# A change to a kernel

A Trainium2 kernel in raw Bass. Each change is traced through the code before it is run; then its result is given, and at the end why.

## The inputs

From the reference program:

~~~python
D_MODEL = 1024
BATCH = 1
SEQ = 1024
DEPTH = 1
DEC_BATCH = 8
DEC_SEQ = 4
PAST_LEN = 1024
PAGE_SIZE = 128
HEAD_DIM = 64
MIX_W = D_MODEL
N_HEADS = MIX_W // HEAD_DIM
H_FOX = N_HEADS // 2
H_NSA = N_HEADS - H_FOX
NSA_KV = 2
NSA_GH = H_NSA // NSA_KV
FOX_W = H_FOX * HEAD_DIM
NSA_W = H_NSA * HEAD_DIM
KV_W = NSA_KV * HEAD_DIM
CMP_LEN = 32
CMP_STRIDE = 16
CMP_HID = 4 * HEAD_DIM
SEL_LEN = 64
N_SELECT = 16
WINDOW = 512
Q_BLOCK = 128
N_BUCKETS = 32
MAX_DISTANCE = 128
D_FF = ((8 * D_MODEL // 3 + 127) // 128) * 128
CONV_W = 3
FORGET_BIAS = 4.0
IN_COLS = 3 * FOX_W + H_FOX + NSA_W + 6 * KV_W + 3 * H_NSA
EPS = 1e-6
NEG = -1e30
TINY = 1e-30
FORCE_SCORE = 1e4
SCALE = HEAD_DIM ** -0.5
kernel_name = 'hymba_fox_nsa_convffn_step'
_drawn_inputs = setup_inputs
def setup_inputs(seed: int = 0) -> dict:
    key = jax.random.key(seed)
    ks = jax.random.split(key, 24)
    n_pages = PAST_LEN // PAGE_SIZE
    n_used = DEC_BATCH * n_pages
    n_pool = n_used + max(1, n_used // 4)
    w_buf = min(WINDOW, PAST_LEN)
    def nrm(k, shape, s=1.0):
        return s * jax.random.normal(k, shape, jnp.float32)
    page_table = jax.random.permutation(ks[0], n_pool)[:n_used].reshape(DEC_BATCH, n_pages).astype(jnp.int32)
    return {
        'x_prompt': nrm(ks[1], (BATCH, SEQ, D_MODEL)),
        'x_sample': nrm(ks[2], (DEC_BATCH, DEC_SEQ, D_MODEL)),
        'cache_fox_kv': nrm(ks[3], (DEPTH, n_pool, PAGE_SIZE, 2, H_FOX, HEAD_DIM)),
        'cache_fox_logf': jax.nn.log_sigmoid(FORGET_BIAS + nrm(ks[4], (DEPTH, n_pool, PAGE_SIZE, H_FOX))),
        'cache_nsa_kv': nrm(ks[5], (DEPTH, n_pool, PAGE_SIZE, 4, NSA_KV, HEAD_DIM)),
        'state_win_kv': nrm(ks[6], (DEPTH, DEC_BATCH, w_buf, 2, NSA_KV, HEAD_DIM)),
        'state_conv': nrm(ks[7], (DEPTH, DEC_BATCH, CONV_W - 1, D_FF)),
        'page_table': page_table,
        'norm1_g': 1.0 + nrm(ks[8], (DEPTH, D_MODEL), 0.05),
        'w_in': nrm(ks[9], (DEPTH, D_MODEL, IN_COLS), D_MODEL ** -0.5),
        'b_forget': FORGET_BIAS + nrm(ks[10], (DEPTH, H_FOX), 0.1),
        'cmp_pos': nrm(ks[11], (DEPTH, 2, CMP_LEN, HEAD_DIM), 0.1),
        'cmp_w1': nrm(ks[12], (DEPTH, 2, CMP_LEN * HEAD_DIM, CMP_HID), (CMP_LEN * HEAD_DIM) ** -0.5),
        'cmp_b1': nrm(ks[13], (DEPTH, 2, CMP_HID), 0.01),
        'cmp_w2': nrm(ks[14], (DEPTH, 2, CMP_HID, HEAD_DIM), CMP_HID ** -0.5),
        'out_norm_g': 1.0 + nrm(ks[15], (DEPTH, MIX_W), 0.05),
        'w_out': nrm(ks[16], (DEPTH, MIX_W, D_MODEL), MIX_W ** -0.5),
        'norm2_g': 1.0 + nrm(ks[17], (DEPTH, D_MODEL), 0.05),
        'w_gu': nrm(ks[18], (DEPTH, D_MODEL, 2 * D_FF), D_MODEL ** -0.5),
        'conv_w': nrm(ks[19], (DEPTH, CONV_W, D_FF), CONV_W ** -0.5),
        'conv_b': nrm(ks[20], (DEPTH, D_FF), 0.01),
        'w_down': nrm(ks[21], (DEPTH, D_FF, D_MODEL), D_FF ** -0.5),
        'rel_bias': nrm(ks[22], (N_BUCKETS, H_NSA), 0.3),
        'final_norm_g': 1.0 + nrm(ks[23], (D_MODEL,), 0.05),
    }
def setup_inputs(seed=0):
    import zlib
    import numpy as np
    out = dict(_drawn_inputs(seed))
    spreads = {}
    factors = {'cmp_b1': 6.128, 'conv_b': 8.0}
    for name, (base, spread) in spreads.items():
        noise = np.random.default_rng([zlib.crc32(name.encode()), seed]).standard_normal(out[name].shape)
        drawn = base * np.exp(spread * noise) if base else spread * noise
        out[name] = jnp.asarray(drawn.astype(out[name].dtype))
    for name, factor in factors.items():
        out[name] = (out[name] * factor).astype(out[name].dtype)
    return out
~~~

## The kernel

This version passes the check below. Parts that the changes do not touch are left out, as marked.

~~~python
import math
from contextlib import ExitStack
import numpy as np
import concourse.bass as bass
from concourse import mybir
F32 = mybir.dt.float32
BF16 = mybir.dt.bfloat16
FR = mybir.dt.float32r
I32 = mybir.dt.int32
ALU = mybir.AluOpType
ACT = mybir.ActivationFunctionType
AX = mybir.AxisListType.X
ds = bass.ds
P = 128
D = 1024
T = 1024
NB, NQ = 8, 4
NS = NB * NQ
TT = T + NS
NT = T // P
KD = D // P
HD = 64
H = 8
G = 2
GH = H // G
HQ = H * NQ
PAGES = 8
NSTR, CLEN = 16, 32
NC = T // NSTR - 1
NSEL = T // HD + 1
WIN = 512
# ... lines 32 to 42 left out
QR = QB * HQ
class Chain:
    def __init__(self, eng, sem):
        self.eng, self.sem, self.done, self.at = eng, sem, 0, 0
    def enter(self, i, per):
        self.at, self.k, self.per = self.done + i * per, 0, per
    def leave(self, n):
        assert self.k == self.per, (self.k, self.per)
        self.done += n * self.per
        self.at, self.k = self.done, 0
# ... lines 53 to 60 left out
class Phase:
# ... lines 62 to 72 left out
    def sb(self, name, shape, dt=F32):
        return self.stack.enter_context(self.nc.sbuf_tensor(name, shape, dt))
    def far(self, name, shape, dt=F32):
        return self.stack.enter_context(self.nc.sbuf_tensor(name, shape, dt, side="right"))
    def ps(self, name, shape, dt=F32):
        return self.stack.enter_context(self.nc.psum_tensor(name, shape, dt))
    def sem(self, name):
        self.sems.append(self.nc.alloc_semaphore(name))
        return self.sems[-1]
# ... lines 82 to 89 left out
def settled(eng, c):
    eng.sem_inc(c.passed, 1)
def front(c):
# ... lines 93 to 109 left out
    with Phase(nc) as ph:
# ... lines 111 to 118 left out
        rows = [ph.far(f"cmp_rows{i}", [P, 4, 4, 2, HD]) for i in range(SB)]
# ... lines 120 to 174 left out
        s_o = ph.sem("cmp_out_products")
# ... lines 176 to 178 left out
        block = ph.block()
        w1_d = d["cmp_w1"][0]
        def load_rows(eng, which, b, odd):
            for s in range(seqs(b)):
# ... lines 183 to 187 left out
                for p in range(odd, PAGES, 2):
                    side = slice((p % 2) * 64, (p % 2) * 64 + 64)
                    src = d["cache_nsa_kv"][0, ds(pages[p], 1)].rearrange("a (n r) w g e -> (a n) r (w g) e", r=2)
# ... lines 191 to 193 left out
        def _(sp):
            def load_w1(n):
                k, half = n // 2, n % 2
# ... lines 197 to 228 left out
                sp.dma_start(d["tb_d"][h, :, :], bass.AP(d["rep_d"].tensor, h * P * 383 + 127, [[382, P], [1, 256]])).then_inc(s_tb, 16)
# ... lines 230 to 238 left out
        def _(pool):
# ... lines 240 to 260 left out
            for n in (1, 3):
                pool.wait_ge(s_wh, n + 1)
                k, half = n // 2, n % 2
# ... lines 264 to 268 left out
        def _(pe):
            def turn(t):
                b, k, s, half = t
                n = number[t]
                if k == 0 and half == 0:
                    pe.wait_ge(s_rows[0][s], 128 * (b + 1))
                    pe.wait_ge(s_rows[1][s], 128 * (b + 1))
                if n >= 2:
                    pe.wait_ge(s_lo, n - 1)
                for g in range(G):
                    for a in range(2):
                        at = g * 256 + a * P
                        part = rows[s][:, 2 * half + a, 2 * k + g, :, :].rearrange("p r e -> p (r e)")
                        ins = pe.transpose(tr[n % 2][:, at:at + P], part, c.ident[:, :])
                ins.then_inc(s_tr, 1)
            def products(m):
                b, k, a = steps[m]
                S = seqs(b)
# ... lines 287 to 320 left out
            def bias():
# ... lines 322 to 325 left out
            def outputs(b):
                S = seqs(b)
# ... lines 328 to 396 left out
        def _(act):
            def round_w1(n):
                k, half = n // 2, n % 2
                act.wait_ge(s_raw[n % 2], 16 * (n // 2 + 1))
                act.activation(w1[0][:, k, 8 * half:8 * half + 8, :], raw[n % 2][:, :, :], ACT.Copy).then_inc(s_wh, 1)
            def round_rows(t):
                b, k, s, half = t
# ... lines 404 to 438 left out
        def _(dve):
            def rest_w1(n):
                k, half = n // 2, n % 2
# ... lines 442 to 444 left out
            def rest_rows(t):
                b, k, s, half = t
# ... lines 447 to 449 left out
            def results(b):
                S = seqs(b)
# ... lines 452 to 511 left out
    at = nc.sbuf_top
# ... lines 513 to 519 left out
    at = end
# ... lines 521 to 523 left out
def project(c):
# ... lines 525 to 563 left out
    with Phase(nc) as ph:
# ... lines 565 to 586 left out
        s_z = ph.sem("z_copied")
# ... lines 588 to 591 left out
        s_o = [ph.sem(f"z_stored{i}") for i in range(3)]
# ... lines 593 to 600 left out
        block = ph.block()
        def width(ci):
            return chunks[ci][2]
        @block.sync
        def _(sp):
# ... lines 606 to 609 left out
            for t in range(4, NR):
                sp.wait_ge(s_xn, t - 3)
                src = d["x_prompt"][0, t * P:(t + 1) * P, :] if t < NT else d["x_sample"].rearrange("b q n -> (b q) n")
# ... lines 613 to 761 left out
        def _(dve):
# ... lines 763 to 790 left out
            def key_copies(n):
                s = ksteps[n]
                ci, t = steps[s]
                if ci >= 4:
                    j, a, m = third(s)
                    dve.wait_ge(s_z, s + 1)
                    hi, lo = (kt[n % 2][w_][:, :, :].rearrange("p a n -> p (a n)")[:, 0:m] for w_ in range(2))
# ... lines 798 to 921 left out
def misc(c, name, rows, a=None, b=None):
    lo, hi = MISC[name]
    return c.misc[0:rows, lo if a is None else lo + a:hi if b is None else lo + b]
def smisc(c, name, rows, a=None, b=None):
    lo, hi = SMISC[name]
# ... lines 927 to 942 left out
def sample_attention(c):
# ... lines 944 to 946 left out
    kinds = ("f", "s", "w")
    event = lambda B, kind: 3 * B + kinds.index(kind)
    with Phase(nc) as ph:
# ... lines 950 to 956 left out
        sel = ph.sb("sel_pages", [P, QB, 4, 2, 256])
        win = ph.sb("window_rows", [P, QB, 4, 256])
# ... lines 959 to 964 left out
        pT = [ph.sb(f"probs_T{i}", [P, PAGES * QR]) for i in range(2)]
        xt = [t[:, :].rearrange("p (g f n) -> p g f n", g=G, f=8) for t in pT]
        pTn = [ph.sb(f"probs_new_T{i}", [QB * NQ, QR]) for i in range(2)]
        sc = ph.sb("scores_cmp", [QR, NC])
# ... lines 969 to 974 left out
        on = ph.sb("o_nsa_wide", [QR, G * HD])
# ... lines 976 to 978 left out
        co = ph.sb("coef_s", [QR, 2, 8])
        tr = [ph.ps(f"tr{i}", [P, 512]) for i in range(2)]
        S = ph.ps("s_ps", [P, 3 * 512])
        C = ph.ps("c_ps", [P, 512])
        O = ph.ps("o_ps", [P, 512])
# ... lines 984 to 992 left out
        s_q = ph.sem("queries_spread")
# ... lines 994 to 1007 left out
        s_va = ph.sem("values")
# ... lines 1009 to 1014 left out
        s_sh = ph.sem("slc_heads")
# ... lines 1016 to 1023 left out
        block = ph.block()
# ... lines 1025 to 1035 left out
        def fox_pages(eng, which, B, k, tile, w, sem):
            v = pages_of(which, B, k)
            for s in range(QB):
                for g in range(2):
                    src = d["cache_fox_kv"][0, ds(v[s][g], 1)].rearrange("a n w h e -> (a n) w (h e)")
# ... lines 1041 to 1071 left out
        def _(pool):
# ... lines 1073 to 1079 left out
            def load_selected(B):
                for a in range(4):
                    v = pages_of(mybir.EngineType.Pool, B, a)
                    for s in range(QB):
                        for g in range(2):
                            src = d["cache_nsa_kv"][0, ds(v[s][g], 1)].rearrange("a (n r) w g e -> (a n) r (w g e)", r=2)
# ... lines 1086 to 1107 left out
        def _(pe):
# ... lines 1109 to 1195 left out
            def nsa_scores(B, kind):
# ... lines 1197 to 1199 left out
                width, keysT, fresh = (T, ksT, c.ks_new) if kind == "s" else (WIN, kwT, c.kw_new)
# ... lines 1201 to 1208 left out
            def turn(B, kind):
                x = event(B, kind)
                pe.wait_ge(s_ex, x + 1)
                for m in range(1 if kind == "w" else 2):
                    n = number[kind, B, m]
                    free(n)
                    for j in range(4):
                        p = 4 * m + j
                        ins = pe.transpose(tr[n % 2][:, j * P:(j + 1) * P], pr[x % 2][:, p * P:(p + 1) * P], c.ident[:, :])
                    ins.then_inc(s_tr, 1)
                pe.wait_ge(s_pn, x + 1)
                pe.transpose(C[0:QB * NQ, 320:320 + QR], prn[x % 2][:, :, :].rearrange("p s q -> p (s q)"), c.ident[:, :]).then_inc(s_tn, 1)
# ... lines 1221 to 1280 left out
            def gates():
# ... lines 1282 to 1333 left out
        def prompt_pieces(tag):
            _, k, half = tag
# ... lines 1336 to 1381 left out
        def _(dve):
# ... lines 1383 to 1452 left out
            def nsa_out(B):
# ... lines 1454 to 1460 left out
                dve.scalar_tensor_tensor(out=on[:, :], in0=M[:, 2 * P:3 * P], scalar=co[:, B, 5:6], in1=on[:, :],
                                         op0=ALU.mult, op1=ALU.add).then_inc(s_nr, 1)
# ... lines 1463 to 1466 left out
                dve.scalar_tensor_tensor(out=ono[:, :], in0=on[:, HD:2 * HD], scalar=smisc(c, "own_group", QR, 1, 2),
                                         in1=ono[:, :], op0=ALU.mult, op1=ALU.add).then_inc(s_no, 1)
            dve.memset(c.qbd[:, :, :, :], 0.0).then_inc(s_q, 1)
            dve.memset(c.qnd[:, :, :], 0.0).then_inc(s_q, 1)
# ... lines 1471 to 1478 left out
            dve.wait_ge(s_q, 2)
            for h in range(H):
                j, s, g = h // 2, h % 2, h // GH
                q_of = lambda k: c.q_smp[s * HD:(s + 1) * HD, k, j, :].rearrange("p (b q) -> p b q", q=NQ)
                dve.tensor_copy(c.qbd[s * HD:(s + 1) * HD, :, j, h * NQ:(h + 1) * NQ], q_of(0)).then_inc(s_q, 1)
                dve.tensor_copy(c.qnd[g * HD:(g + 1) * HD, :, h * NQ:(h + 1) * NQ], q_of(1)).then_inc(s_q, 1)
            dve.wait_ge(s_ln, 16 * NB)
            dve.tensor_tensor_scan(c.cum[0:64, T:T + NQ], c.one[0:64, :].to_broadcast([64, NQ]), lfn[:, :],
                                   c.cum[0:64, T - 1:T], op0=ALU.mult, op1=ALU.add).then_inc(s_q, 1)
# ... lines 1488 to 1498 left out
            dve.tensor_copy(c.vc_p[:, :], M[0:NC, HD:HD + P]).then_inc(s_pv, 1)
# ... lines 1500 to 1522 left out
class AttentionInputs:
    def __init__(self, c, ph):
        kinds = ("fox", "sel", "win")
        self.q = {kind: [ph.sb(f"pa_q_{kind}{u}", [P, T], FR) for u in range(2)] for kind in ("fox", "nsa")}
        self.k = {kind: [[ph.sb(f"pa_k_{kind}{u}{w_}", [P, T], FR) for w_ in range(2)] for u in range(2)] for kind in kinds}
        self.v = {kind: [ph.sb(f"pa_v_{kind}{u}", [P, NT, 2, HD], FR) for u in range(2)] for kind in kinds}
        self.v_raw = [ph.sb(f"pa_v_raw{u}", [P, NT, HD]) for u in range(2)]
        self.s_fl = [ph.sem(f"pa_fox_loaded{u}") for u in range(2)]
        self.s_nl = [ph.sem(f"pa_nsa_q_loaded{u}") for u in range(2)]
        self.s_kl = [ph.sem(f"pa_group_k_loaded{u}") for u in range(2)]
        self.s_fv = [ph.sem(f"pa_fox_v_loaded{u}") for u in range(2)]
        self.s_gv = [ph.sem(f"pa_group_v_loaded{n}") for n in range(4)]
# ... lines 1535 to 1540 stand in the diff
            for r in range(2):
                pool.dma_start(self.k["fox"][u][w_][r * HD:(r + 1) * HD, :], d["kf_d"][w_, ds(h, 1)].rearrange("a e n -> (a e) n")).then_inc(self.s_fl[u], 16)
    def load_nsa(self, pool, d, h, u):
        for w_ in range(2):
# ... lines 1545 to 1550 stand in the diff
        pool.tensor_tensor(dst[:, 0:NT, 1, :], raw[:, :, :], dst[:, 0:NT, 0, :], ALU.subtract).then_inc(sem, 1)
# ... lines 1552 to 1565 stand in the diff
        s_sh = ph.sem("ca_shifted")
        s_e = ph.sem("ca_exps")
        s_t = ph.sem("ca_turned")
        s_c = ph.sem("ca_turned_copied")
        s_o = ph.sem("ca_values")
        s_co = ph.sem("ca_coef_done")
        s_n = ph.sem("ca_out")
# ... lines 1573 to 1580 stand in the diff
                for kind, src in (("sel", "ks_d"), ("win", "kw_d")):
                    for w_ in range(2):
                        for r in range(2):
                            pool.dma_start(pa.k[kind][u][w_][r * HD:(r + 1) * HD, :], d[src][w_, u]).then_inc(pa.s_kl[u], 16)
            for u in range(2):
                pool.wait_ge(pa.s_fv[u], 16)
                pa.split_values(pool, pa.v["fox"][u], pa.v_raw[u], pa.s_vs[u], u + 1)
# ... lines 1588 to 1706 stand in the diff
    jobs = [(u, kind) for u in range(2) for kind in kinds]
    NH = 4
    NJ = len(jobs)
    units = [(i, j, t) for i in range(NH) for j in range(NJ) for t in range(NT)]
    NU = len(units)
    PJ = NT // 2
# ... lines 1713 to 1719 left out
    def slots(s):
        i, j, t = units[s]
        out = []
        for key in range(t, first_tile(s) - 1, -1):
            r = t // 2 * 2 + 1 - key
            out.append((key, NT if jobs[j][1] == "win" and t % 2 == 0 and r == 5 else r))
        return out
    def pair_slots(p):
        seen = dict((slot, key) for s in (2 * p, 2 * p + 1) for key, slot in slots(s))
        return sorted(seen.items())
    chunks = [(s, a, min(4, tiles(s) - a)) for s in range(NU) for a in range(0, tiles(s), 4)]
    of_unit = [[n for n, ch in enumerate(chunks) if ch[0] == s] for s in range(NU)]
    NCK = len(chunks)
# ... lines 1733 to 1740 stand in the diff
        nm = ph.sb("pa_neg_max", [P, NK])
        sm = ph.sb("pa_sums", [P, NK])
        co = ph.sb("pa_coef", [P, NJ * NT])
        S = [ph.ps(f"pa_s{i}", [P, T]) for i in range(2)]
# ... lines 1745 to 1752 stand in the diff
        s_t = ph.sem("pa_turned")
        s_ca = ph.sem("pa_copied_act")
        s_cd = ph.sem("pa_copied_dve")
        s_o = ph.sem("pa_values")
        s_ev = ph.sem("pa_values_copied")
        s_bk = ph.sem("pa_values_turned")
        s_n = ph.sem("pa_out")
        s_co = ph.sem("pa_coef_done")
# ... lines 1761 to 1763 left out
        block = ph.block()
        def fox_free(eng, i, u):
            eng.wait_ge(s_o, i * (NJ * PJ) + (3 * u + 1) * PJ + 1)
            settled(eng, c)
        def nsa_free(eng, i, u):
            eng.wait_ge(s_o, i * (NJ * PJ) + (3 * u + 3) * PJ + 1)
# ... lines 1770 to 1797 stand in the diff
                        pool.tensor_copy(t[:, slot, half, :], c.zero[:, :].to_broadcast([P, P])).then_inc(s_z, 1)
            pool.sem_inc(s_mg, 2)
            pool.sem_inc(s_mc, 1)
            def turn(i, last):
                for j, (u, kind) in enumerate(jobs):
                    h = i + GH * u
                    pool.wait_ge(s_mg, 6 * i + j + 2)
                    pool.wait_ge(s_co, 6 * i + j + 1)
                    settled(pool, c)
                    coef = co[:, j * NT:(j + 1) * NT].rearrange("p (t a) -> p t a", a=1).to_broadcast([P, NT, HD])
                    if kind == "fox":
                        pool.tensor_tensor(c.o[:, :, ds(h * HD, HD)], oj[j % 2][:, :, :], coef, ALU.mult).then_inc(s_mg, 1)
                    else:
                        dst = c.o[:, :, ds(h * HD + D // 2, HD)]
                        pool.tensor_tensor(oj[j % 2][:, :, :], oj[j % 2][:, :, :], coef, ALU.mult).then_inc(s_mc, 1)
                        pool.wait_ge(s_mc, 4 * i + (2 * u + (kind == "win")) + 2)
                        settled(pool, c)
                        pool.tensor_tensor(dst, dst, oj[j % 2][:, :, :], ALU.add).then_inc(s_mg, 1)
# ... lines 1816 to 1820 left out
                    if kind == "sel":
                        pool.wait_ge(pa.s_fv[u], 16 * i + 32)
                        settled(pool, c)
                        pa.split_values(pool, v["fox"][u], pa.v_raw[u], pa.s_vs[u], 2 * i + u + 7)
                    if kind == "win":
                        nsa_free(pool, i, u)
                        pa.load_nsa(pool, d, h + 1, u)
            with pool.Fori(0, 3) as i:
                turn(i, False)
            turn(3, True)
        @block.tensor
        def _(pe):
# ... lines 1833 to 1839 stand in the diff
                n = tiles(s) * P
                if t == 0 and kind == "fox":
                    pe.wait_ge(pa.s_fl[u], 96 * i + 96)
                if t == 0 and kind == "sel":
                    pe.wait_ge(pa.s_nl[u], 32 * i + 32)
                    pe.wait_ge(pa.s_kl[u], 16 * 8)
                pe.wait_ge(s_m, max(0, s - 1) + 1)
                k0 = first_tile(s) * P
                fox = kind == "fox"
# ... lines 1849 to 1858 left out
                ins.then_inc(s_s, 1)
            def turn(n):
                s, a, m = chunks[n]
                if n == of_unit[s][0]:
                    pe.wait_ge(s_e, s + 1)
                if n >= 2:
                    pe.wait_ge(s_cd, n - 1)
                for x, (key, slot) in enumerate(slots(s)[a:a + m]):
                    at = (key - first_tile(s)) * P
                    ins = pe.transpose(PT[n % 2][:, x * P:(x + 1) * P], sc[s % 3][:, at:at + P], c.ident[:, :])
                ins.then_inc(s_t, 1)
            def values(p, begin, end):
                i, j, t = units[2 * p]
                u, kind = jobs[j]
                mine = pair_slots(p)
                n = 2 * len(mine)
# ... lines 1875 to 1880 stand in the diff
                        pe.wait_ge(pa.s_gs, 4)
                    pe.wait_ge(s_n, max(1, p))
                for y in range(begin, end):
                    slot, key = mine[y // 2]
                    ins = pe.matmul(O[p % 2][:, 0:2 * P], v[kind][u][:, key, :, :].rearrange("p w e -> p (w e)"),
                                    pT[p % 2][y % 2][:, slot, :, :].rearrange("p a n -> p (a n)"),
                                    start=y == 0, stop=y == n - 1)
                    if y == n - 1:
                        ins.then_inc(s_o, 1)
# ... lines 1890 to 1898 stand in the diff
                rounds = max(1, len(now[0]) + len(now[1]))
                p = (s - 4) // 2
                live = 0 <= p < NPR
                x = 0
                for side in range(2):
                    if s + side < NU:
                        scores(s + side)
# ... lines 1906 to 1915 left out
        def _(act):
            for s in range(NU + 6):
                if 0 <= s - 1 < NU:
# ... lines 1919 to 1921 left out
                    act.activation(sc[e % 3][:, 0:n], sc[e % 3][:, 0:n], ACT.Exp, bias=nm[:, e % NK:e % NK + 1], scale=-1.0,
                                   accum_out=sm[:, e % NK:e % NK + 1]).then_inc(s_e, 1)
                if s >= 6 and s % 2 == 0 and (s - 6) // 2 < NPR:
                    p = (s - 6) // 2
                    act.wait_ge(s_o, p + 2)
                    act.wait_ge(s_bk, max(0, p - 1) + 1)
                    act.activation(oT[p % 2][:, :], O[p % 2][:, 0:2 * P], ACT.Copy).then_inc(s_ev, 1)
                if 0 <= s - 2 < NU:
                    e = s - 2
                    p = e // 2
                    act.wait_ge(s_o, max(1, p))
                    for n in of_unit[e]:
                        _, a, m = chunks[n]
                        slot = slots(e)[a][1]
                        act.wait_ge(s_t, n + 2)
                        act.activation(pT[p % 2][0][:, slot:slot + m, e % 2, :], PT[n % 2][:, 0:m * P].rearrange("p (m n) -> p m n", n=P),
                                       ACT.Copy).then_inc(s_ca, 1)
        @block.vector
        def _(dve):
# ... lines 1941 to 1947 stand in the diff
                n = tiles(s) * P
                if t == 0 and kind == "fox":
                    dve.wait_ge(s_fb[u], 16 * i + 16)
                if t == 0 and kind == "sel":
                    dve.wait_ge(s_nb[u], 32 * i + 32)
                dve.wait_ge(s_t, of_unit[s - 3][-1] + 2 if s >= 3 else 1)
                dve.wait_ge(s_s, s + 1)
                settled(dve, c)
                row = bias[kind][u][:, 0:n] if kind == "fox" else bias[kind][u][:, width[kind] - n:width[kind]]
                dve.tensor_tensor_reduce(out=sc[s % 3][:, 0:n], in0=S[s % 2][:, 0:n], in1=row, scale=-1.0, scalar=3e38,
                                         op0=ALU.add, op1=ALU.min, accum_out=nm[:, s % NK:s % NK + 1]).then_inc(s_m, 1)
            def output(p):
                s = 2 * p + 1
                i, j, t = units[s]
                u, kind = jobs[j]
# ... lines 1963 to 1969 stand in the diff
                        dve.wait_ge(s_mg, NJ * (i - 1) + j + 3)
                    cj = co[:, j * NT:(j + 1) * NT]
                    ins = dve.reciprocal(cj, sm[:, (s + 1 - NT) % NK:(s + 1 - NT) % NK + NT])
                    if kind != "fox":
                        chain.enter(0, 1)
                        chain(ins)
                        chain.leave(1)
                        h = i + GH * u
                        g0 = h + (H if kind == "sel" else 2 * H)
                        ins = dve.tensor_tensor(cj, cj, c.gates[:, 0:NT, g0:g0 + 1].rearrange("p t a -> p (t a)"), ALU.mult)
                    ins.then_inc(s_co, 1)
            for s in range(NU + 8):
                if s < NU:
                    bias_and_max(s)
                if 0 <= s - 2 < NU:
                    e = s - 2
                    for n in of_unit[e]:
                        _, a, m = chunks[n]
                        slot = slots(e)[a][1]
                        hi, lo = (pT[e // 2 % 2][w_][:, slot:slot + m, e % 2, :] for w_ in range(2))
                        dve.wait_ge(s_ca, n + 1)
                        dve.tensor_tensor(lo, PT[n % 2][:, 0:m * P].rearrange("p (m n) -> p m n", n=P), hi, ALU.subtract).then_inc(s_cd, 1)
                if s >= 7 and s % 2 == 1 and (s - 7) // 2 < NPR:
                    output((s - 7) // 2)
def output_and_norm(c, oT, wo, gate):
# ... lines 1995 to 1997 left out
    with Phase(nc) as ph:
# ... lines 1999 to 2026 left out
        block = ph.block()
# ... lines 2028 to 2034 left out
        def _(sp):
            sp.dma_start(g1[:, :], d["out_norm_g"][0:1, :].to_broadcast([P, D])).then_inc(s_g1, 16)
            for k in range(0, KD, 2):
                sp.dma_start(raw[:, k, :], d["w_out"][0, k * P:(k + 1) * P, :]).then_inc(s_w[k], 16)
            sp.dma_start(x_s[0:NS, :], d["os_d"]).then_inc(s_xs, 16)
            for t, rows in enumerate(ROWS):
                if t >= 3:
                    sp.wait_ge(s_st[t % 3], 16 * (t // 3))
                    sp.wait_ge(s_xn2, t - 2)
                src = d["x_prompt"][0, t * P:(t + 1) * P, :] if t < NT else d["x_sample"].rearrange("b q n -> (b q) n")
                sp.dma_start(x[t % 3][0:rows, :], src).then_inc(s_x[t % 3], 16)
                if t == 0:
                    sp.dma_start(g2[:, :], d["norm2_g"][0:1, :].to_broadcast([P, D])).then_inc(s_g2, 16)
            sp.wait_ge(s_t1, NT)
            gate.load(sp, 0)
# ... lines 2050 to 2141 left out
        def _(dve):
# ... lines 2143 to 2159 left out
            def add(t):
# ... lines 2161 to 2198 left out
        def _(pool):
            for k in range(1, KD, 2):
                pool.dma_start(raw[:, k, :], d["w_out"][0, k * P:(k + 1) * P, :]).then_inc(s_w[k], 16)
            for k in range(0, KD, 2):
                pool.wait_ge(s_wh, k + 1)
                pool.tensor_tensor(wo[1][:, k, :], raw[:, k, :], wo[0][:, k, :], ALU.subtract).then_inc(s_wp, 1)
            for t, rows in enumerate(ROWS):
                pool.wait_ge(s_v, t + 1)
                pool.dma_start(d["x1_d"][t * P:t * P + rows, :], x[t % 3][0:rows, :]).then_inc(s_st[t % 3], 16)
                if t == NT - 1:
                    gate.rest(pool, 0)
            for i in range(3):
                pool.wait_ge(s_st[i], 16 * 3)
# ... lines 2212 to 2237 left out
def gate_up(c, hT, act_T, gate, first, s_first):
    nc, d = c.nc, c.d
    SG = NQ + 2
    with Phase(nc) as ph:
        w, ws, s_w, s_hi, s_lo = gate.w, gate.ws, gate.s_w, gate.s_hi, gate.s_lo
        at = gate.end
# ... lines 2244 to 2266 left out
        s_z = ph.sem("halo_zeroed")
# ... lines 2268 to 2274 left out
        block = ph.block()
        NE = (NF + 3) // 4
        @block.sync
        def _(sp):
            sp.dma_start(cw_rows[0:3 * NF, :], d["conv_w"][0].rearrange("w (f p) -> (w f) p", p=P)).then_inc(s_ld, 16)
            sp.dma_start(cw_rows[3 * NF:4 * NF, :], d["conv_b"][0].rearrange("(f p) -> f p", p=P)).then_inc(s_ld, 16)
            sp.dma_start(rows_io[0:2 * NB, :], d["state_conv"][0].rearrange("b r n -> (b r) n")).then_inc(s_ld, 16)
            with sp.Fori(1, NF) as f:
                for side in range(2):
                    sp.wait_ge(s_lo[side], f)
                    sp.dma_start(w[side][:, :, :], gate.d[:, :, ds(f * P + side * FF, P)]).then_inc(s_w[side], 16)
            sp.dma_start(first[:, :, :], d["w_down"][0, 0:2 * P, 0:D // 2].rearrange("(f p) n -> p f n", p=P)).then_inc(s_first, 16)
# ... lines 2287 to 2402 left out
        def _(pool):
            with pool.Fori(1, NF) as f:
                for side in range(2):
                    pool.wait_ge(s_hi[side], f + 1)
                    pool.tensor_tensor(ws[side][1][:, :, :], w[side][:, :, :], ws[side][0][:, :, :], ALU.subtract).then_inc(s_lo[side], 1)
            pool.wait_ge(s_xc, NE)
            pool.dma_start(d["conv_p"][0, 0], rows_io[0:2, :]).then_inc(s_st, 16)
            pool.dma_start(d["conv_s"][0].rearrange("b r n -> (b r) n"), rows_io[2:2 + 2 * NB, :]).then_inc(s_st, 16)
            pool.wait_ge(s_st, 32)
# ... lines 2412 to 2420 left out
def down(c, act_T, first, s_first):
    nc, d = c.nc, c.d
    HW, HT, HF = D // 2, T // 2, NF // 2
# ... lines 2424 to 2433 left out
    with Phase(nc) as ph:
# ... lines 2435 to 2440 left out
        parts = ph.sb("y_s_parts", [P, 2, HW])
# ... lines 2442 to 2461 left out
        s_z = ph.sem("y_ss_zeroed")
# ... lines 2463 to 2468 left out
        block = ph.block()
# ... lines 2470 to 2606 left out
        def _(dve):
# ... lines 2608 to 2615 left out
            def add(p, i):
# ... lines 2617 to 2676 left out
        def _(pool):
            for s, (p, k) in enumerate(steps):
                if W_POOL[p]:
                    w_loaded(pool, p, k)
                    if s >= 2:
                        pool.wait_ge(s_lo, 2 * (s - 2) + 1)
                    combine(pool, w_sum[s % 2][:, :], w_raw(p, k, 0), w_raw(p, k, 1), PRODUCTS[p][1][1][1]).then_inc(s_sum, 1)
                elif A_POOL[p]:
                    if s >= 2:
                        pool.wait_ge(s_lo, 2 * (s - 2) + 2)
                    combine(pool, a_sum[s % 2][:, :], a_raw(p, k, 0), a_raw(p, k, 1), PRODUCTS[p][0][1][1]).then_inc(s_sum, 1)
# ... lines 2688 to 2697 left out
MISC = {}
SMISC = {}
def constants():
# ... lines 2701 to 2718 left out
    parts, own = {}, {}
# ... lines 2720 to 2734 left out
    for b in range(NB):
        ne[b * H:(b + 1) * H, b] = -(np.arange(H)[:, None] == np.arange(HQ)[None, :] // NQ).astype(np.float32)
    own["neg_head"] = ne.reshape(P, NB * HQ)
    seen = np.ones((P, NT, H), np.float32)
    seen[0:CLEN - 1, 0] = 0
    parts["seen"] = seen.reshape(P, NT * H)
    own["causal_new"] = np.where(np.arange(NQ)[None, :] > query[:, None], np.float32(NEG), np.float32(0))
    spread = np.zeros((P, 2, P), np.float32)
# ... lines 2743 to 2749 stand in the diff
        MISC[k] = (at, at + v.shape[1])
        at += v.shape[1]
    c["c_misc"] = np.concatenate(list(parts.values()), axis=1).astype(np.float32)
    at = 0
    for k, v in own.items():
        SMISC[k] = (at, at + v.shape[1])
        at += v.shape[1]
    c["c_smisc"] = np.concatenate(list(own.values()), axis=1).astype(np.float32)
    return c
def build(nc, d):
    c = Ctx(nc, d)
    with Phase(nc) as top, nc.allow_non_contiguous_dma(reason="small tables of single elements"):
        c.passed = top.sem("passed")
        c.ident = top.sb("ident", [P, P])
        c.ident16 = top.sb("ident16", [P, P], BF16)
        c.causal16 = top.sb("causal16", [P, P], BF16)
        c.one = top.sb("one", [P, 1])
        c.zero = top.sb("zero", [P, 1])
        with Phase(nc) as mix:
            c.cb = mix.sb("cb", [P, H, 119])
            c.misc = mix.sb("misc", [P, d["c_misc"].shape[1]])
            c.gates = mix.sb("gates", [P, 9, 24])
# ... lines 2772 to 2805 left out
            with Phase(nc) as inputs:
                pa = AttentionInputs(c, inputs)
# ... lines 2808 to 2810 left out
            oT = late.far("o_T_hi", [P, KD, TT], FR), late.far("o_T_lo", [P, KD, TT], FR)
# ... lines 2812 to 2853 left out
~~~

## The check

Each version is built for the chip and then run in the instruction-level simulator with its race detector on. The run must end, and the outputs must be finite and agree with the reference within bounds. A version can fail by a data race, a semaphore race, a deadlock, NaN or inf, wrong values, a read of memory that it has not written, or a refusal by the build. The simulator fills memory that was never written with NaN and refuses most reads of bytes that still belong to an earlier tile.

## Change 1, to the kernel above

~~~diff
--- before.py
+++ after.py
@@ -1535,6 +1535,11 @@
         self.s_vh = ph.sem("pa_v_rounded")
         self.s_vs = [ph.sem(f"pa_fox_v_split{u}") for u in range(2)]
         self.s_gs = ph.sem("pa_group_v_split")
+        self.width = {"fox": T, "sel": T, "win": WIN + P}
+        self.bias = {kind: [ph.sb(f"pa_bias_{kind}{i}", [P, self.width[kind]]) for i in range(2)] for kind in kinds}
+        self.s_fb = [ph.sem(f"pa_fox_bias_loaded{u}") for u in range(2)]
+        self.s_nb = [ph.sem(f"pa_nsa_bias_loaded{u}") for u in range(2)]
+        self.s_bz = ph.sem("pa_bias_filled")
     def load_fox(self, pool, d, h, u):
         for w_ in range(2):
             pool.dma_start(self.q["fox"][u][w_ * HD:(w_ + 1) * HD, :], d["qfs_d"][w_, ds(h, 1)].rearrange("a e n -> (a e) n")).then_inc(self.s_fl[u], 16)
@@ -1545,6 +1550,12 @@
             pool.dma_start(self.q["nsa"][u][w_ * HD:(w_ + 1) * HD, :], d["qns_d"][w_, ds(h, 1)].rearrange("a e n -> (a e) n")).then_inc(self.s_nl[u], 16)
     def load_fox_values(self, sp, d, h, u):
         sp.dma_start(self.v_raw[u][:, :, :], d["fox_kv_p"][0, 0, :, 1, ds(h, 1), :].rearrange("(t p) a e -> p t (a e)", p=P)).then_inc(self.s_fv[u], 16)
+    def load_fox_bias(self, sp, d, h, u):
+        sp.dma_start(self.bias["fox"][u][:, :], d["nc_d"][ds(h, 1), :].to_broadcast([P, T])).then_inc(self.s_fb[u], 16)
+    def load_nsa_bias(self, sp, d, h, u):
+        for kind in ("sel", "win"):
+            sp.dma_start(self.bias[kind][u][:, self.width[kind] - 256:self.width[kind]],
+                         d["tb_d"][ds(h, 1)].rearrange("a p n -> (a p) n")).then_inc(self.s_nb[u], 16)
     def split_values(self, pool, dst, raw, sem, at):
         pool.tensor_copy(dst[:, 0:NT, 0, :], raw[:, :, :]).then_inc(self.s_vh, 1)
         pool.wait_ge(self.s_vh, at)
@@ -1552,14 +1563,14 @@
 def compressed_attention(c, pa):
     nc, d = c.nc, c.d
     with Phase(nc) as ph:
-        q = [ph.sb(f"ca_q{i}", [P, GH, P]) for i in range(2)]
+        q = ph.sb("ca_q", [P, GH, T])
         sc = [ph.sb(f"ca_scores{i}", [P, H, NC]) for i in range(2)]
         pT = [ph.sb(f"ca_probs_T{i}", [NC, H, P]) for i in range(2)]
         g_raw = [ph.sb(f"pa_group_v_raw{n}", [P, NT, HD]) for n in range(2)]
         mx = ph.sb("ca_max", [P, 2, H])
-        co = ph.sb("ca_coef", [P, 2, H])
-        S = [ph.ps(f"ca_s{i}", [P, G, 512]) for i in range(2)]
-        T_ = ph.ps("ca_t", [P, H, P])
+        co = ph.sb("ca_coef", [P, NT, H])
+        S = [ph.ps(f"ca_s{i}", [P, 512]) for i in range(2)]
+        T_ = [ph.ps(f"ca_t{i}", [P, H, P]) for i in range(2)]
         O = [ph.ps(f"ca_o{i}", [P, H, HD]) for i in range(2)]
         s_q = [ph.sem(f"ca_q_loaded{i}") for i in range(2)]
         s_s = ph.sem("ca_scored")
@@ -1573,8 +1584,32 @@
         s_ch = ph.sem("ca_chain")
         block = ph.block()
         group = [(kind, u) for u in range(2) for kind in ("sel", "win")]
+        halves = [slice(i * T // 2, (i + 1) * T // 2) for i in range(2)]
+        @block.sync
+        def _(sp):
+            for i, half in enumerate(halves):
+                for g in range(G):
+                    sp.dma_start(q[g * HD:(g + 1) * HD, :, half],
+                                 d["qn_d"][g * GH:(g + 1) * GH, :, half].rearrange("h e n -> e h n")).then_inc(s_q[i], 16)
+            sp.wait_ge(s_q[1], 32)
+            for u in range(2):
+                pa.load_fox_bias(sp, d, GH * u, u)
+                pa.load_fox_values(sp, d, GH * u, u)
+            for n, (kind, u) in enumerate(group):
+                if n >= 2:
+                    sp.wait_ge(pa.s_gs, n - 1)
+                src = d["nsa_kv_p"][0, 0, :, 3, u, :] if kind == "sel" else d["vw_d"][:, u * HD:(u + 1) * HD]
+                sp.dma_start(g_raw[n % 2][:, :, :], src.rearrange("(t p) e -> p t e", p=P)).then_inc(pa.s_gv[n], 16)
+            for u in range(2):
+                pa.load_nsa_bias(sp, d, GH * u, u)
         @block.gpsimd
         def _(pool):
+            for u in range(2):
+                pool.memset(pa.bias["sel"][u][:, 0:T - 256], 0.0).then_inc(pa.s_bz, 1)
+                pool.memset(pa.bias["win"][u][:, P:WIN + P - 256], 0.0)
+                pool.tensor_copy(pa.bias["win"][u][:, 0:P], misc(c, "wmask", P)).then_inc(pa.s_bz, 1)
+            pool.wait_ge(s_q[0], 32)
+            pool.wait_ge(s_q[1], 32)
             for u in range(2):
                 pa.load_fox(pool, d, GH * u, u)
                 pa.load_nsa(pool, d, GH * u, u)
@@ -1588,119 +1623,89 @@
             for n, (kind, u) in enumerate(group):
                 pool.wait_ge(pa.s_gv[n], 16)
                 pa.split_values(pool, pa.v[kind][u], g_raw[n % 2], pa.s_gs, n + 3)
-        U = 4
-        NTURN = NT // U
-        @block.sync
-        def _(sp):
-            sp.sem_inc(s_s, 2)
-            with sp.Fori(0, NTURN) as i:
-                for u in range(U):
-                    t = U * i + u
-                    sp.wait_ge(s_s, t + 1)
-                    for g in range(G):
-                        sp.dma_start(q[u % 2][g * HD:(g + 1) * HD, :, :],
-                                     d["qn_d"][g * GH:(g + 1) * GH, :, ds(t * P, P)].rearrange("h e n -> e h n")).then_inc(s_q[u % 2], 16)
-            for u in range(2):
-                pa.load_fox_values(sp, d, GH * u, u)
-            for n, (kind, u) in enumerate(group):
-                if n >= 2:
-                    sp.wait_ge(pa.s_gs, n - 1)
-                src = d["nsa_kv_p"][0, 0, :, 3, u, :] if kind == "sel" else d["vw_d"][:, u * HD:(u + 1) * HD]
-                sp.dma_start(g_raw[n % 2][:, :, :], src.rearrange("(t p) e -> p t e", p=P)).then_inc(pa.s_gv[n], 16)
         @block.tensor
         def _(pe):
-            pe.sem_inc(s_t, 2)
-            pe.sem_inc(s_o, 2)
-            with pe.Fori(0, NTURN) as i:
-                def scores(u):
-                    t = U * i + u
-                    pe.wait_ge(s_q[u % 2], 32 * (U // 2) * i + 32 * (u // 2 + 1))
-                    pe.wait_ge(s_sh, t + 1)
-                    for h in range(H):
-                        rows = slice(h // GH * HD, (h // GH + 1) * HD)
-                        ins = pe.matmul(S[u % 2][:, h // GH, h % GH * NC:(h % GH + 1) * NC], q[u % 2][rows, h % GH, :], c.kc_p[rows, :],
-                                        start=True, stop=True)
-                    ins.then_inc(s_s, 1)
-                def turn(u):
-                    t = U * i + u
-                    pe.wait_ge(s_e, t + 1)
-                    pe.wait_ge(s_c, t + 1)
-                    settled(pe, c)
-                    for h in range(H):
-                        ins = pe.transpose(T_[0:NC, h, :], sc[u % 2][:, h, :], c.ident[:, :])
-                    ins.then_inc(s_t, 1)
-                def values(u):
-                    t = U * i + u
-                    pe.wait_ge(s_c, t + 2)
-                    pe.wait_ge(s_n, t + 1)
-                    for h in range(H):
-                        g = h // GH
-                        ins = pe.matmul(O[u % 2][:, h, :], pT[u % 2][:, h, :], c.vc_p[:, g * HD:(g + 1) * HD], start=True, stop=True)
-                    ins.then_inc(s_o, 1)
-                for x in range(U + 2):
-                    if x < U:
-                        scores(x)
-                    if 0 <= x - 1 < U:
-                        turn(x - 1)
-                    if 0 <= x - 2 < U:
-                        values(x - 2)
+            def scores(t):
+                if t % (NT // 2) == 0:
+                    pe.wait_ge(s_q[t // (NT // 2)], 32)
+                if t >= 2:
+                    pe.wait_ge(s_sh, t - 1)
+                for h in range(H):
+                    rows = slice(h // GH * HD, (h // GH + 1) * HD)
+                    ins = pe.matmul(S[t % 2][:, h * NC:(h + 1) * NC], q[rows, h % GH, t * P:(t + 1) * P], c.kc_p[rows, :],
+                                    start=True, stop=True)
+                ins.then_inc(s_s, 1)
+            def turn(t):
+                pe.wait_ge(s_e, t + 1)
+                if t >= 2:
+                    pe.wait_ge(s_c, t - 1)
+                for h in range(H):
+                    ins = pe.transpose(T_[t % 2][0:NC, h, :], sc[t % 2][:, h, :], c.ident[:, :])
+                ins.then_inc(s_t, 1)
+            def values(t):
+                pe.wait_ge(s_c, t + 1)
+                if t >= 2:
+                    pe.wait_ge(s_n, t - 1)
+                for h in range(H):
+                    g = h // GH
+                    ins = pe.matmul(O[t % 2][:, h, :], pT[t % 2][:, h, :], c.vc_p[:, g * HD:(g + 1) * HD], start=True, stop=True)
+                ins.then_inc(s_o, 1)
+            for x in range(NT + 2):
+                if x < NT:
+                    scores(x)
+                if 0 <= x - 2 < NT:
+                    values(x - 2)
+                if 0 <= x - 1 < NT:
+                    turn(x - 1)
         @block.scalar
         def _(act):
-            act.sem_inc(s_c, 1)
-            with act.Fori(0, NTURN) as i:
-                for x in range(U + 1):
-                    if x < U:
-                        act.wait_ge(s_sh, U * i + x + 3)
-                        act.activation(sc[x % 2][:, :, :], sc[x % 2][:, :, :], ACT.Exp).then_inc(s_e, 1)
-                    if x >= 1:
-                        u = x - 1
-                        act.wait_ge(s_t, U * i + u + 3)
-                        act.wait_ge(s_o, U * i + u + 1)
-                        act.activation(pT[u % 2][:, :, :], T_[0:NC, :, :], ACT.Copy).then_inc(s_c, 1)
+            for x in range(NT + 1):
+                if 0 <= x - 1 < NT:
+                    t = x - 1
+                    act.wait_ge(s_t, t + 1)
+                    if t >= 2:
+                        act.wait_ge(s_o, t - 1)
+                    act.activation(pT[t % 2][:, :, :], T_[t % 2][0:NC, :, :], ACT.Copy).then_inc(s_c, 1)
+                if x < NT:
+                    act.wait_ge(s_sh, x + 1)
+                    act.activation(sc[x % 2][:, :, :], sc[x % 2][:, :, :], ACT.Exp).then_inc(s_e, 1)
         @block.vector
         def _(dve):
             chain = Chain(dve, s_ch)
-            dve.sem_inc(s_n, 2)
-            dve.sem_inc(s_sh, 2)
-            with dve.Fori(0, NTURN) as i:
-                chain.enter(i, U * 5)
-                def shifted(u):
-                    t = U * i + u
-                    x = sc[u % 2]
-                    dve.wait_ge(s_s, t + 3)
-                    dve.wait_ge(s_t, t + 1)
-                    grouped = lambda y: y.rearrange("p (g h) n -> p g h n", g=G)
-                    chain(dve.tensor_tensor(grouped(x[:, :, :]), S[u % 2][:, :, 0:GH * NC].rearrange("p g (h n) -> p g h n", h=GH),
-                                            grouped(c.cb[:, :, ds(56 - 8 * t, NC)]), ALU.add))
-                    chain(dve.tensor_reduce(mx[:, u % 2, :], x[:, :, :], AX, ALU.max))
-                    dve.tensor_tensor(x[:, :, :], x[:, :, :],
-                                      mx[:, u % 2, :].rearrange("p (h a) -> p h a", a=1).to_broadcast([P, H, NC]),
-                                      ALU.subtract).then_inc(s_sh, 1)
-                def coefficients(u):
-                    t = U * i + u
-                    cf = co[:, u % 2, :]
-                    dve.wait_ge(s_e, t + 1)
-                    dve.wait_ge(s_n, t + 1)
-                    chain(dve.tensor_reduce(cf, sc[u % 2][:, :, :], AX, ALU.add))
-                    chain(dve.reciprocal(cf, cf))
-                    chain(dve.tensor_tensor(cf, cf, c.gates[:, ds(t, 1), 0:H].rearrange("p a h -> p (a h)"), ALU.mult))
-                    lo = MISC["seen"][0]
-                    dve.tensor_tensor(cf, cf, c.misc[:, ds(lo + 8 * t, 8)], ALU.mult).then_inc(s_co, 1)
-                def output(u):
-                    t = U * i + u
-                    dve.wait_ge(s_co, t + 1)
-                    dve.wait_ge(s_o, t + 3)
-                    dve.tensor_tensor(c.o[:, ds(t, 1), D // 2:D].rearrange("p a (h e) -> p (a h) e", h=H), O[u % 2][:, :, :],
-                                      co[:, u % 2, :].rearrange("p (h a) -> p h a", a=1).to_broadcast([P, H, HD]),
-                                      ALU.mult).then_inc(s_n, 1)
-                for x in range(U + 2):
-                    if x < U:
-                        shifted(x)
-                    if 0 <= x - 1 < U:
-                        coefficients(x - 1)
-                    if 0 <= x - 2 < U:
-                        output(x - 2)
-            chain.leave(NTURN)
+            chain.enter(0, NT * 5)
+            lo = MISC["seen"][0]
+            def shifted(t):
+                x = sc[t % 2]
+                dve.wait_ge(s_s, t + 1)
+                if t >= 2:
+                    dve.wait_ge(s_t, t - 1)
+                chain(dve.tensor_tensor(x[:, :, :], S[t % 2][:, 0:H * NC].rearrange("p (h n) -> p h n", h=H),
+                                        c.cb[:, :, 56 - 8 * t:56 - 8 * t + NC], ALU.add))
+                chain(dve.tensor_reduce(mx[:, t % 2, :], x[:, :, :], AX, ALU.max))
+                dve.tensor_tensor(x[:, :, :], x[:, :, :],
+                                  mx[:, t % 2, :].rearrange("p (h a) -> p h a", a=1).to_broadcast([P, H, NC]),
+                                  ALU.subtract).then_inc(s_sh, 1)
+            def coefficients(t):
+                cf = co[:, t, :]
+                dve.wait_ge(s_e, t + 1)
+                chain(dve.tensor_reduce(cf, sc[t % 2][:, :, :], AX, ALU.add))
+                chain(dve.reciprocal(cf, cf))
+                chain(dve.tensor_tensor(cf, cf, c.gates[:, t:t + 1, 0:H].rearrange("p a h -> p (a h)"), ALU.mult))
+                dve.tensor_tensor(cf, cf, c.misc[:, lo + 8 * t:lo + 8 * t + 8], ALU.mult).then_inc(s_co, 1)
+            def output(t):
+                dve.wait_ge(s_co, t + 1)
+                dve.wait_ge(s_o, t + 1)
+                dve.tensor_tensor(c.o[:, t:t + 1, D // 2:D].rearrange("p a (h e) -> p (a h) e", h=H), O[t % 2][:, :, :],
+                                  co[:, t, :].rearrange("p (h a) -> p h a", a=1).to_broadcast([P, H, HD]),
+                                  ALU.mult).then_inc(s_n, 1)
+            for x in range(NT + 2):
+                if x < NT:
+                    shifted(x)
+                if 0 <= x - 1 < NT:
+                    coefficients(x - 1)
+                if 0 <= x - 2 < NT:
+                    output(x - 2)
+            chain.leave(1)
 def prompt_attention(c, pa):
     nc, d = c.nc, c.d
     kinds = ("fox", "sel", "win")
@@ -1733,8 +1738,7 @@
     with Phase(nc) as ph:
         q, k, v = pa.q, pa.k, pa.v
         oj = [ph.sb(f"pa_job_out{i}", [P, NT, HD]) for i in range(2)]
-        width = {"fox": T, "sel": T, "win": WIN + P}
-        bias = {kind: [ph.sb(f"pa_bias_{kind}{i}", [P, width[kind]]) for i in range(2)] for kind in kinds}
+        width, bias, s_fb, s_nb = pa.width, pa.bias, pa.s_fb, pa.s_nb
         sc = [ph.sb(f"pa_scores{i}", [P, T]) for i in range(3)]
         pT = [split(ph, f"pa_probs_T{i}", [P, NT + 1, 2, P]) for i in range(2)]
         oT = [ph.sb(f"pa_out_T{i}", [P, 2 * P]) for i in range(2)]
@@ -1745,8 +1749,6 @@
         PT = [ph.ps(f"pa_t{i}", [P, 4 * P]) for i in range(2)]
         O = [ph.ps(f"pa_o{i}", [P, 512]) for i in range(2)]
         s_z = ph.sem("pa_zeroed")
-        s_fb = [ph.sem(f"pa_fox_bias_loaded{u}") for u in range(2)]
-        s_nb = [ph.sem(f"pa_nsa_bias_loaded{u}") for u in range(2)]
         s_s = ph.sem("pa_scored")
         s_m = ph.sem("pa_biased")
         s_e = ph.sem("pa_exps")
@@ -1770,28 +1772,16 @@
             settled(eng, c)
         @block.sync
         def _(sp):
-            def fox_bias(h, u):
-                sp.dma_start(bias["fox"][u][:, :], d["nc_d"][ds(h, 1), :].to_broadcast([P, T])).then_inc(s_fb[u], 16)
-            def nsa_bias(h, u):
-                for kind in ("sel", "win"):
-                    sp.dma_start(bias[kind][u][:, width[kind] - 256:width[kind]], d["tb_d"][ds(h, 1)].rearrange("a p n -> (a p) n")).then_inc(s_nb[u], 16)
-            for u in range(2):
-                fox_bias(GH * u, u)
-                nsa_bias(GH * u, u)
             with sp.Fori(0, 3) as i:
                 for u in range(2):
                     h = i + GH * u + 1
                     fox_free(sp, i, u)
                     pa.load_fox_values(sp, d, h, u)
-                    fox_bias(h, u)
+                    pa.load_fox_bias(sp, d, h, u)
                     nsa_free(sp, i, u)
-                    nsa_bias(h, u)
+                    pa.load_nsa_bias(sp, d, h, u)
         @block.gpsimd
         def _(pool):
-            for u in range(2):
-                pool.memset(bias["sel"][u][:, 0:T - 256], 0.0).then_inc(s_z, 1)
-                pool.memset(bias["win"][u][:, P:WIN + P - 256], 0.0)
-                pool.tensor_copy(bias["win"][u][:, 0:P], misc(c, "wmask", P)).then_inc(s_z, 1)
             for both in pT:
                 for t in both:
                     for slot, half in ((0, 0), (NT, 1)):
@@ -1833,7 +1823,6 @@
             pe.sem_inc(s_t, 1)
             pe.sem_inc(s_o, 1)
             pe.sem_inc(s_bk, 1)
-            pe.wait_ge(s_z, 12)
             def scores(s):
                 i, j, t = units[s]
                 u, kind = jobs[j]
@@ -1875,6 +1864,8 @@
                 begin, end = math.ceil(n * begin), math.ceil(n * end)
                 if begin == 0 and end > 0:
                     pe.wait_ge(s_cd, of_unit[2 * p + 1][-1] + 1)
+                    if p == 0:
+                        pe.wait_ge(s_z, 8)
                     if t == 0 and kind == "fox":
                         pe.wait_ge(pa.s_vs[u], i + 1)
                     if t == 0 and kind == "sel":
@@ -1890,9 +1881,8 @@
             def back(p):
                 pe.wait_ge(s_ev, p + 1)
                 for half in range(2):
-                    at = 2 * P + half * HD
-                    ins = pe.matmul(O[p % 2][:, at:at + HD], oT[p % 2][:, half * P:(half + 1) * P], misc(c, "add_halves", P),
-                                    start=True, stop=True)
+                    at = 2 * P + half * P
+                    ins = pe.transpose(O[p % 2][:, at:at + P], oT[p % 2][:, half * P:(half + 1) * P], c.ident[:, :])
                 ins.then_inc(s_bk, 1)
             for s in range(0, NU + 8, 2):
                 now = [of_unit[e] if 0 <= e < NU else [] for e in (s - 2, s - 1)]
@@ -1941,7 +1931,7 @@
             chain = Chain(dve, s_ch)
             dve.sem_inc(s_m, 1)
             dve.sem_inc(s_n, 1)
-            dve.wait_ge(s_z, 4)
+            dve.wait_ge(pa.s_bz, 4)
             def bias_and_max(s):
                 i, j, t = units[s]
                 u, kind = jobs[j]
@@ -1963,7 +1953,8 @@
                 if t == 1:
                     dve.wait_ge(s_mg, NJ * i + j + 1)
                 dve.wait_ge(s_bk, p + 2)
-                dve.tensor_copy(oj[j % 2][:, t - 1:t + 1, :], O[p % 2][:, 2 * P:2 * P + 2 * HD].rearrange("p (t e) -> p t e", t=2)).then_inc(s_n, 1)
+                dve.tensor_reduce(oj[j % 2][:, t - 1:t + 1, :], O[p % 2][:, 2 * P:4 * P].rearrange("p (t w e) -> p t e w", t=2, w=2),
+                                  AX, ALU.add).then_inc(s_n, 1)
                 if t == NT - 1:
                     dve.wait_ge(s_e, s + 1)
                     if i:
@@ -2743,7 +2734,6 @@
     for B in range(2):
         spread[:NS, B] = np.arange(NS)[:, None] == ((QB * B + seq) * NQ + query)[None, :]
     own["spread"] = spread.reshape(P, 2 * P)
-    parts["add_halves"] = np.concatenate([np.eye(HD, dtype=np.float32)] * 2)
     own["own_seq"] = (np.arange(QB * NQ)[None, :] // NQ == seq[:, None]).astype(np.float32)
     at = 0
     for k, v in parts.items():
~~~

### Trace

1. The hunks, in order.
   - `AttentionInputs` gains `width`, six `bias` tiles, `s_fb`, `s_nb`, `s_bz`, `load_fox_bias` and `load_nsa_bias`.
   - `compressed_attention`: `q` becomes one [P, 4, 1024] tile, `co` [P, 8, 8], `S` two tiles of 512 columns, `T_` two tiles.
   - A new sync block loads queries, biases and values. GpSimd fills the constant bias parts and waits on `s_q`.
   - The four-way Fori bodies on PE, ACT and DVE become unrolled loops over 8 tiles. The initial `sem_inc`s and one `settled` go.
   - `prompt_attention` takes the biases from `pa`. The bias fills and first loads go. PE's `s_z >= 12` moves to `s_z >= 8` in `values`.
   - `back` uses transposes into 256 columns of `O`. `output` reduces over w. DVE waits for `s_bz >= 4`. The constant `add_halves` goes.

2. PSUM in `compressed_attention`. `S` is 2 tiles of one bank. `T_` is 8*128*4 = 4096 B, two banks, twice, so 4. `O` is 8*64*4 = 2048 B, one bank, twice, so 2. The sum is 8 of 8. Head 7 of `S` ends at column 8*63 = 504, inside its bank; heads 0 to 3 of `T_` end at column 512, so no output crosses a bank.

3. SBUF. The prompt phase had the biases already, so only their owner changes. In the compressed phase, the local tiles are `q` 16384, `sc` 4032, `pT` 8192, `g_raw` 4096 and `mx` plus `co` 320, about 33 KB. The prompt phase holds with the same `pa`: `oj` 4096, `sc` 12288, `pT` 4*9216 = 36864 and `oT` 2048, over 55 KB. The printed tiles of the compressed phase stay below those of the prompt phase.

4. Query loads. Each half has two DMAs of 16, so `s_q[i]` reaches 32 only when both landed, the full-count condition that the Trainium skill's DMA page asks for. `scores(0)` waits `s_q[0]`, and `scores(4)` waits `s_q[1]`. Tiles 0 to 3 read columns 0:512, half 0; tiles 4 to 7 read 512:1024. The group rows 0:64 and 64:128 match `c.kc_p[rows, :]`.

5. PE buffers. Can `scores(2)` overwrite `S[0]` early? It waits `s_sh >= 1`, raised by the last instruction of `shifted(0)`, whose first one read `S[0]` and was chained. `turn(2)` waits `s_c >= 1`, the copy out of `T_[0]`. `values(2)` waits `s_n >= 1`, the output of tile 0. For t = 7 the values are 6, 6 and 6, covering tiles 0 to 5. Each reused bank is released first, and concurrent reads are in the other parity's banks.

6. `pT` and `sc`. ACT's copy t waits `s_o >= t - 1`, so values(t-2) has read `pT[t % 2]`. `shifted(t)` waits `s_t >= t - 1`, so turn(t-2) has read `sc[t % 2]`. The DVE reader, the sum in `coefficients(t-2)`, comes earlier on DVE and is a chained instruction. The exp of t-2 precedes turn(t-2) by `s_e`.

7. `mx[:, t % 2, :]`: is the subtract of t-2, not chained, still reading when the maximum of t writes? Between them `coefficients(t-2)` waits `s_e >= t-1`; the exp it counts had waited `s_sh >= t-1`, the subtract's own increment. Ordered. `co` has a row per tile, so nothing is reused, and `output` waits `s_co >= t+1` before reading it.

8. Chain count. `shifted` has 2 chained calls and `coefficients` 3, so 8 tiles give 40. `enter(0, NT * 5)` and `leave(1)` agree with that.

9. Deadlock. PE runs scores 0; scores 1, turn 0; scores 2, values 0, turn 1. ACT runs exp 0; copy 0, exp 1; copy 1, exp 2. DVE runs shifted 0; shifted 1, coefficients 0; shifted 2, coefficients 1, output 0.
   - `values(0)` needs copy 0, which needs turn 0, which needs exp 0.
   - turn 1 needs exp 1, issued after copy 0, with shifted 1 behind it.
   - shifted 2 needs turn 0 and scores 2, and scores 2 needs shifted 0.
   - At x = 5, `values(3)` needs copy 3 (turn 3, made at x = 4), and turn 4 needs exp 4 after copy 3.
   - At the end PE has x = 8: values 6, turn 7, and x = 9: values 7, which needs copy 7 at ACT's x = 8.
   Every edge points back.

10. Indices. `c.cb` columns run 56:119 at t = 0, 32:95 at t = 3 and 0:63 at t = 7, inside 119. `seen` is read at `lo + 8*t` for 8 columns, 64 in all.

11. Bias fills and loads. `sel`: memset 0:768, DMA 768:1024. `win`: copy 0:128, memset 128:384, DMA 384:640. The pieces are disjoint and cover the widths. `s_bz` gets 2 per u, 4 in all, as DVE waits. GpSimd touches SBUF only. `s_fb[u]` reaches 16 and DVE waits 16 for i = 0. `s_nb[u]` gets two DMAs, 32, as waited. Later loads follow `fox_free` and `nsa_free` as before. `nc_d` and `tb_d` are read one phase earlier: the printed compressed phase writes neither, and the `tb_d` store stands in `front`. The store of `nc_d` is left out.

12. Value loads. The `g_raw` loads keep `s_gs >= n - 1` for n = 2, 3. `s_vh` targets stay 1, 2, then 3 to 6. GpSimd's new waits on `s_q` depend only on SP's first four DMAs, which wait for nothing.

13. The moved `s_z` wait. The zero copies number 2*2*2 = 8. ACT may now write `pT` while GpSimd zeroes it: do they overlap? GpSimd writes slot 0 half 0 and slot 8 half 1. Even t gives slots from `t + 1 - key`, at least 1, or slot 8, in half 0. Odd t gives 0 to 7 in half 1. DVE's `lo` uses the same slots. They are disjoint, and PE's first read of `pT`, `values(0)`, waits for 8. Later values follow on the same queue.

14. `back`. `oT` has rows (w e) and 128 queries per half; the transpose gives [queries, (w e)] at columns 256:384 and 384:512 of the one-bank `O`. `"p (t w e) -> p t e w"` with X summed gives hi + lo, the old product with two stacked identities. Both transpose operands are fp32, and the reduce has one PSUM input, legal for VectorE.

15. Can `back(p)`'s flag clear a sum in the same bank? The Trainium skill's PSUM page says such a start clears the bank's bits. `values(p+2)` waits `s_n >= p+2`, so with the initial 1, output p has finished, and `back(p)` before it. The sum of p itself is evacuated under `s_ev >= p+1`. No group is open then. DVE reads after `s_bk >= p+2`.

16. Removed constant. The only printed reader of `add_halves` was `back`; offsets and the `c.misc` width are computed from the tables. The purpose of the dropped `settled(pe, c)` is not shown beyond an increment of `c.passed`; the data orderings found in steps 5 to 7 do not use it.

17. The riskiest new access is ACT's write to `pT` beside GpSimd's zeroing, closed by the slot split and `pe.wait_ge(s_z, 8)`. Next is the wider write to `O`, closed by `pe.wait_ge(s_n, max(1, p))`. No fault was found, so the forecast is a pass, with some doubt left by hidden uses of the removed constant and of `settled`.

Verdict before the run: it passes the check (chance of passing: 86 in 100).

### Result

The version failed with a data race.

~~~text
PsumBankConflict: PSUM bank conflict (core 0): PE WRITE(ca_s0) and the earlier PE WRITE(ca_s0) both use PSUM bank 0, partitions 0-31, and nothing orders them: the earlier instruction is PE instruction #3349 and engine PE is only synchronized with PE instructions through #3345. PSUM collision: two Tensor Engine matmuls from different row tiles (stationary operands at SBUF partitions 0 and 64, tiling mode 64x128) write the same PSUM bank quadrant (partitions 0-127 and 0-127) without ordering. The PE array runs different row tiles of one tiling mode concurrently; on trn2 this is NRT error 1004 (PSUM_COLLISION) at 4 or more fp32 columns per matmul and silently wrong sums at 1-2 columns.
Prior Instruction I-10785 :  PE Matmult out=[dt.float32@ca_s0_set+189:[[512, 128], [1, 63]]] in=[dt.float32@kc_prompt_set:[[63, 64], [1, 63]], dt.float32@ca_q_set+3072:[[4096, 64], [1, 128]]] start_tensor_calc=True stop_tensor_calc=True tile_size=(64, 128) tile_position=(0, 0) 
Current Instruction I-10786 :  PE Matmult out=[dt.float32@ca_s0_set+252:[[512, 128], [1, 63]]] in=[dt.float32@kc_prompt_set+4032:[[63, 64], [1, 63]], dt.float32@ca_q_set+262144:[[4096, 64], [1, 128]]] start_tensor_calc=True stop_tensor_calc=True tile_size=(64, 128) tile_position=(64, 0) 
~~~

## Trying a fix

The message names two PE writes to `ca_s0`, bank 0: the earlier at column 189 = 3*63 with row tile 0, the current at 252 = 4*63 with row tile 64. They are heads 3 and 4 of one `scores` call. `rows` moves from partitions 0:64 to 64:128 at h = GH, so the two matmuls may run together, and no wait stands between them. The old `S`, [P, G, 512], gave each group its own bank; the change's `[P, 512]` packs both into one. Step 2 only counted banks and columns. A repair can use separate banks or completion order inside the call. All eight banks are taken, so four for `S` would undo the second `T_`. A wait on head 3 keeps both pairs. `turn` and `values` each keep one row tile.

~~~diff
--- before.py
+++ after.py
@@ -1633,4 +1633,7 @@
                 for h in range(H):
                     rows = slice(h // GH * HD, (h // GH + 1) * HD)
+                    if h == GH:
+                        ins.then_inc(s_s, 1)
+                        pe.wait_ge(s_s, 2 * t + 1)
                     ins = pe.matmul(S[t % 2][:, h * NC:(h + 1) * NC], q[rows, h % GH, t * P:(t + 1) * P], c.kc_p[rows, :],
                                     start=True, stop=True)
@@ -1677,5 +1680,5 @@
             def shifted(t):
                 x = sc[t % 2]
-                dve.wait_ge(s_s, t + 1)
+                dve.wait_ge(s_s, 2 * t + 2)
                 if t >= 2:
                     dve.wait_ge(s_t, t - 1)
~~~

Head 3 now raises `s_s` to 2t + 1, and head 4 waits for it, so the row tiles are ordered. Head 7 raises it to 2t + 2, which `shifted` awaits before reading. Tile t + 2 still follows through `s_sh`. No semaphore or bank is added, and PE's wait needs only its own issued matmuls, so no deadlock arises. The main doubt is a second fault hidden in the later bias or `back` changes. Chance of passing: 84 in 100.

The patched version passed the check.

The pass confirms that a completion wait between heads 3 and 4 removes the conflict, and that no second fault stops the check; the patched version was not run on a chip. It cures the fault: nothing in the check is loosened, and the two row tiles are really ordered. It keeps both `S` and both `T_` tiles, and gives up the concurrency of the two groups inside each `scores(t)`. No other printed place needs the same repair.

## Why change 1 failed

The deciding rule stands in the Trainium skill's PSUM page: different row tiles may not write one bank × quadrant at the same time, disjoint columns included, and software has to order them. Before the change nothing had to order them, because the index `h // GH` put each group's writes in a bank of its own.

The fault is also one on a chip: for such unordered writes the page reports error 1004 at four or more columns, and these matmuls have 63. This kernel was not run on one.

The trace in hindsight. Step 2 fell short: its counts are right, but it missed the conflict. It noted "Head 7 of `S` ends at column 8*63 = 504, inside its bank" and tested only capacity. Step 4 had the other half, "The group rows 0:64 and 64:128 match `c.kc_p[rows, :]`", and never joined it to the bank. Step 5 checked reuse of `S[0]` against earlier tiles, not the eight matmuls inside one `scores(t)`.

The removed line `S = [ph.ps(f"ca_s{i}", [P, G, 512]) for i in range(2)]` was the sign to follow: a dimension of size G disappeared while `rows` still switched by group. Step 17 therefore named the wrong riskiest access. The bank total of 8 in step 2 held, and so did the chain count of 40 and the slot split of step 13. That total also bore on the repair: with every bank taken, the patched version orders the groups by `s_s` and needs no further bank.

To carry over. When a change merges PSUM banks, list for every matmul into the merged bank the start partition of its operands: two with K = 64 at partitions 0 and 64 are different row tiles, and in one tiling mode neither disjoint columns nor TensorE program order makes them safe in one bank × quadrant. Give each row tile its own bank, or put a completion wait between them.
